# A change to a kernel

A Trainium2 kernel in raw Bass. Each change is traced through the code before it is run; then its result is given, and at the end why.

## The inputs

From the reference program:

~~~python
D_MODEL = 2048
BATCH = 1
SEQ = 256
DEPTH = 1
CHUNK = 64
D_MIX = D_MODEL
D_A = D_MIX // 2
D_B = D_MIX // 4
D_C = D_MIX - D_A - D_B
CONV_A = 3
GMLP_BLOCK = 128
HEADS_B = 4
HEAD_DIM_B = D_B // HEADS_B
CONV_C = 31
D_IN = 3 * D_A + 2 * D_B + 2 * D_C
N_EXPERTS = 32
N_GROUPS = 8
EXPERTS_PER_GROUP = N_EXPERTS // N_GROUPS
TOP_K = 2
D_EXPERT = D_MODEL // 4
MOE_BLOCK = 256
LN_EPS = 1e-5
DEEPNORM_ALPHA = (2 * DEPTH) ** 0.25
DEEPNORM_BETA = (8 * DEPTH) ** -0.25
kernel_name = "hybrid_conv_gmlp_conformer_grouped_moe_deepnorm"
_drawn_inputs = setup_inputs
def setup_inputs(seed: int = 0) -> dict:
    key = jax.random.key(seed)
    ks = jax.random.split(key, 24)
    L, D, E, F = DEPTH, D_MODEL, N_EXPERTS, D_EXPERT
    nrm = lambda k, shape, scale: jax.random.normal(k, shape, jnp.float32) * scale
    return {
        "x": nrm(ks[0], (BATCH, SEQ, D), 1.0),
        "ln_in_g": 1.0 + nrm(ks[1], (D,), 0.02),
        "ln_in_b": nrm(ks[2], (D,), 0.02),
        "w_in": nrm(ks[3], (L, D, D_IN), D ** -0.5),
        "conv_a": nrm(ks[4], (L, CONV_A, D_A), CONV_A ** -0.5),
        "gate_ws": nrm(ks[5], (L, HEADS_B, GMLP_BLOCK, GMLP_BLOCK), GMLP_BLOCK ** -0.5),
        "gate_bs": 1.0 + nrm(ks[6], (L, HEADS_B, GMLP_BLOCK), 0.1),
        "ln_v_g": 1.0 + nrm(ks[7], (L, D_B), 0.02),
        "ln_v_b": nrm(ks[8], (L, D_B), 0.02),
        "conv_c": nrm(ks[9], (L, CONV_C, D_C), CONV_C ** -0.5),
        "conv_c_b": nrm(ks[10], (L, D_C), 0.02),
        "ln_c_g": 1.0 + nrm(ks[11], (L, D_C), 0.02),
        "ln_c_b": nrm(ks[12], (L, D_C), 0.02),
        "w_out": nrm(ks[13], (L, D_MIX, D), DEEPNORM_BETA * D_MIX ** -0.5),
        "ln1_g": 1.0 + nrm(ks[14], (L, D), 0.02),
        "ln1_b": nrm(ks[15], (L, D), 0.02),
        "w_router": nrm(ks[16], (D, E), D ** -0.5),
        "b_router": nrm(ks[17], (E,), 0.01),
        "w1": nrm(ks[18], (L, E, D, F), D ** -0.5),
        "w3": nrm(ks[19], (L, E, D, F), D ** -0.5),
        "w2": nrm(ks[20], (L, E, F, D), DEEPNORM_BETA * F ** -0.5),
        "ln2_g": 1.0 + nrm(ks[21], (L, D), 0.02),
        "ln2_b": nrm(ks[22], (L, D), 0.02),
    }
def setup_inputs(seed=0):
    import zlib
    import numpy as np
    out = dict(_drawn_inputs(seed))
    spreads = {}
    factors = {'ln_v_g': 8.0,
     'ln_v_b': 14.447,
     'conv_c_b': 3.38,
     'ln_c_g': 13.762,
     'ln_c_b': 8.0,
     'ln2_g': 7.641,
     'ln2_b': 7.818}
    for name, (base, spread) in spreads.items():
        noise = np.random.default_rng([zlib.crc32(name.encode()), seed]).standard_normal(out[name].shape)
        drawn = base * np.exp(spread * noise) if base else spread * noise
        out[name] = __import__('jax').numpy.asarray(drawn.astype(out[name].dtype))
    for name, factor in factors.items():
        out[name] = (out[name] * factor).astype(out[name].dtype)
    return out
~~~

## The kernel

This version passes the check below. Parts that the changes do not touch are left out, as marked.

~~~python
from contextlib import ExitStack
import concourse.bass as bass
from concourse import mybir
P = 128
F32 = mybir.dt.float32
F32R = mybir.dt.float32r
I32 = mybir.dt.int32
ALU = mybir.AluOpType
ACT = mybir.ActivationFunctionType
AX_X = mybir.AxisListType.X
EPS = 1e-5
ALPHA = 2.0 ** 0.25
FAR = 1e30
def hybrid_layer(nc, x, ln_in_g, ln_in_b, w_in, conv_a, gate_ws, gate_bs, ln_v_g, ln_v_b,
                 conv_c, conv_c_b, ln_c_g, ln_c_b, w_out, ln1_g, ln1_b, w_router, b_router,
                 w1, w3, w2, ln2_g, ln2_b, out):
    _, SEQ, D = x.shape
    TT = SEQ // P
    KT = D // P
    TAPS_A, D_A = conv_a.shape[1:]
    TAPS_C, D_C = conv_c.shape[1:]
    HEADS = gate_ws.shape[1]
    BLK = gate_ws.shape[2]
    D_B = ln_v_g.shape[1]
    E = w_router.shape[1]
    FE = w1.shape[3]
    FT = FE // P
    CW = 512
    CT = CW // P
    NG, GE = 8, 4
    CAP = 64
    BLOCKS = SEQ // CAP
    PAIRS = E // 2
    NC = D // CW
    N_IN = w_in.shape[2] // CW
    N_OUT = NC
    N_MIX = N_IN + N_OUT
    STEP_UNITS = 12
    SLOTS = 8
    TWO = 2
    HALF = KT // 2
    ROW_A = TAPS_C + 3
    ROWS = ROW_A + 2 * TAPS_A
    PAD_A, PAD_C = TAPS_A - 1, TAPS_C - 1
    assert TT == 2 and BLK == P and D_A == 2 * CW and D_B == D_C == CW and HEADS == CT
    assert TWO * STEP_UNITS % SLOTS == 0 and PAIRS % TWO == 0
    UNIT = 4
    UNITS = KT // UNIT
    U_LEN = UNIT * CW
    UNIT_FLOATS = 2 * U_LEN
    assert UNIT_FLOATS == HALF * CW == TT * D
    N_UNITS = N_MIX * UNITS
    SPLITS = 3
    PRODUCTS = ((0, 0), (0, 1), (1, 0))
    GROUPS = KT // 4
    in_order = [t * GROUPS + q for q in range(GROUPS) for t in range(TT)]
    brought = {g: (e, n) for e, groups in enumerate(((0, 2, 3, 4, 6, 7), (1, 5))) for n, g in enumerate(groups)}
    def pool_lows(u):
        return u - u // UNITS
    B0, C0, XA0 = 0, D_A, 2 * D_A
    U0 = 3 * D_A
    V0, CA0, CG0 = U0 + D_B, U0 + 2 * D_B, U0 + 2 * D_B + D_C
    in_cols = [CA0, CG0, V0, U0] + [c + h * CW for h in range(2) for c in (C0, XA0, B0)]
    N_FIRST = 4
    assert len(in_cols) == N_IN
    with ExitStack() as ctx:
        def sb(name, shape, dt=F32):
            return ctx.enter_context(nc.sbuf_tensor(name, shape, dt))
        def sem(name):
            return ctx.enter_context(nc.semaphore(name))
        def aligned():
            return (nc.sbuf_base + 31) // 32 * 32
        ring_at = aligned()
        ring = sb("ring", [P, SLOTS - 2, UNIT_FLOATS])
        slot0 = sb("slot0", [P, UNIT_FLOATS])
        area_a = sb("area_a", [P, TT, D])
        area_b = sb("area_b", [P, TT, D])
        c_at = aligned()
        area_c = sb("area_c", [P, KT, SEQ])
        area_d = sb("area_d", [P, KT, SEQ])
        area_g = sb("area_g", [P, 2, D])
        psum = ctx.enter_context(nc.psum_tensor("psum", [P, 8, CW], F32))
        raw_bytes = 4 * 2 * UNIT_FLOATS
        w_part = [[nc.alloc_sbuf_tensor_at(f"w_{name}{b}", [P, UNIT, CW], F32R,
                                           offset=ring_at + raw_bytes + 4 * U_LEN * (2 * b + i))
                   for i, name in enumerate(("high", "low"))] for b in range(SPLITS)]
# ... lines 87 to 90 left out
        def raw_unit(u):
            u = u % UNITS
            return ring[:, u // 2, (u % 2) * U_LEN:(u % 2 + 1) * U_LEN].rearrange("p (k c) -> p k c", k=UNIT)
        flat_a = area_a[:].rearrange("p t d -> p (t d)")
        flat_g = area_g[:].rearrange("p t d -> p (t d)")
        def quarter(flat, n):
            return flat[:, n * CT * SEQ:(n + 1) * CT * SEQ]
        plain = quarter(flat_a, 0).rearrange("p (c s) -> p c s", c=CT)
        sigm = quarter(flat_a, 1).rearrange("p (c s) -> p c s", c=CT)
        work = quarter(flat_a, 2).rearrange("p (c s) -> p c s", c=CT)
        v_rows = quarter(flat_a, 3).rearrange("p (k c) -> p k c", k=2)
        u_cm = quarter(flat_g, 0).rearrange("p (c s) -> p c s", c=CT)
        v_tm = quarter(flat_g, 1).rearrange("p (t c) -> p t c", t=TT)
        yc = quarter(flat_g, 2).rearrange("p (c s) -> p c s", c=CT)
        gate_shift = quarter(flat_g, 3)[:, 0:HEADS * BLK].rearrange("p (h i) -> p h i", h=HEADS)
        at = 0
        smalls = []
        for parts, width in ((CT, PAD_C + SEQ), (CT, PAD_A + SEQ), (1, CW), (CT, ROWS), (HEADS, BLK), (HEADS, BLK),
                             (1, P)):
            smalls.append(slot0[:, at:at + parts * width].rearrange("p (c s) -> p c s", c=parts))
            at += parts * width
        assert at <= UNIT_FLOATS
        glu, gated_x, rows_all, chan, ws_raw, ws_t, ln_all = smalls
        ln_rows = ln_all[0:2 * KT, 0, :]
        rows = rows_all[0:ROWS, 0, :]
        ln_chan = sb("ln_chan", [P, 4, KT])
        gain = sb("gain", [P, 2, KT])
        ident = sb("ident", [P, P])
        ones = sb("ones", [P, P])
        mean_w = sb("mean_w", [P, P])
        before = sb("before", [P, P])
        slot_no = sb("slot_no", [P, 2 * TT, CAP])
        group_key = sb("group_key", [P, TT, NG])
        expert_key = sb("expert_key", [P, TT, E])
        b_rt = sb("b_rt", [P, E])
        stats = sb("stats", [P, TT, NC, 6])
        mv = sb("mv", [P, TT, 2])
        rstd = sb("rstd", [P, TT, 4])
        v_stats = sb("v_stats", [P, TT, 6])
        c_rstd = sb("c_rstd", [P, 2, SEQ])
        rank = sb("rank", [P, TT, (BLOCKS + 1) * E])
        gate = sb("gate", [P, TT, (BLOCKS + 1) * E])
        one_hot = sb("one_hot", [P, TT, 2, CAP])
        one_hot_g = sb("one_hot_g", [P, TT, 2, CAP])
        one_hot_gt = sb("one_hot_gt", [P, TT, P])
        overflow = sb("overflow", [P, 1], I32)
        flat_d = area_d[:].rearrange("p k s -> p (k s)")
        y_sb = flat_d[:, 0:NC * CW].rearrange("p (b d) -> p b d", b=NC)
        silu_h, hidden, hidden_2, rt_2 = (flat_d[:, n * CW:(n + 1) * CW] for n in (4, 5, 6, 7))
        hidden_t = hidden_2.rearrange("p (f s) -> p f s", f=FT)
        rt = rt_2.rearrange("p (n w) -> p n w", w=TT * E)
        ln2_scale, ln2_shift = slot0[:, 0:D], slot0[:, D:2 * D]
        router_w = sb("router_w", [P, 2 * KT * E])
        w_rt, w_scaled = (router_w[:, n * KT * E:(n + 1) * KT * E].rearrange("p (k e) -> p k e", k=KT)
                          for n in range(2))
# ... lines 146 to 149 left out
        def slot(m):
            return slots[m % SLOTS].rearrange("p (i k f) -> p i k f", i=2, k=UNIT)
        gathered = area_c[:].rearrange("p k s -> p (k s)")[:, 0:KT * P].rearrange("p (k s) -> p k s", k=KT)
        s_rt, s_g2, s_gain = sem("router_weights_loaded"), sem("ln2_rows_loaded"), sem("gain_loaded")
        s_x = [sem(f"x_loaded{t}") for t in range(TT)]
        s_small, s_ws, s_g, s_vrow, s_out = (
            sem(n) for n in ("rows_loaded", "ws_loaded", "ln_rows_loaded", "v_rows_loaded", "stored"))
        raw_loaded = [sem(f"raw_unit_loaded{i}") for i in range(UNITS)]
        s_ln, ln_turned, ln_chan_ready = sem("ln_rows_loaded_small"), sem("ln_rows_turned"), sem("ln_chan_ready")
        h_cm_ready = [sem(f"h_channel_major_ready{i}") for i in range(2)]
        first_low, in_low_pool = sem("first_low_half_ready"), sem("in_low_pool_ready")
        loaded = [sem(f"expert_unit_loaded{i}") for i in range(SLOTS)]
        high_ready, pool_low, dve_low = sem("high_ready"), sem("pool_low_ready"), sem("dve_low_ready")
        in_high, in_low = sem("in_high_ready"), sem("in_low_ready")
        consts = sem("consts_ready")
        units_done = sem("units_done")
        experts_done = sem("expert_units_done")
        drained = [sem(f"psum_drained{i}") for i in range(3)]
        extra_ready, extra_drained = sem("extra_ready"), sem("extra_drained")
        dve_step = sem("dve_step")
        var_ready, root_ready = sem("var_ready"), sem("root_ready")
        scale_ready, normed, stats_done = sem("norm_scale_ready"), sem("normed"), sem("stats_done")
        h0_ready, vn_ready, conv_c_step = sem("h0_ready"), sem("vn_ready"), sem("conv_c_step")
        z_ready, z_used, y_b_done = sem("z_ready"), sem("z_used"), sem("y_b_done")
        c_mean, c_sq, c_var, c_varused, c_norm, yc_done = (
            sem(n) for n in ("c_mean_ready", "c_squares_ready", "c_var_ready", "c_var_used", "c_normed", "y_c_done"))
        conv_step = sem("conv_a_step")
        x1_ready = sem("scaled_x1_ready")
        w_sums_ready, rows_summed, rows_kept = sem("w_sums_ready"), sem("rows_summed"), sem("rows_kept")
        r_turned, r_kept, logits_fixed = sem("sums_turned"), sem("sums_kept"), sem("logits_fixed")
        logits_ready, probs_ready, picks_ready, ranks_ready = (
            sem(n) for n in ("logits_ready", "probs_ready", "picks_ready", "ranks_ready"))
        flag_ready = sem("flag_ready")
        onehot_ready, gated_ready = sem("onehot_ready"), sem("gated_onehot_ready")
        gather_ready, gather_drained = sem("gather_ready"), sem("gather_drained")
        silu_ready, hidden_ready = sem("silu_ready"), sem("hidden_ready")
        ht_ready, ht_drained = sem("hidden_t_ready"), sem("hidden_t_drained")
        gt_ready, gt_drained = sem("onehot_t_ready"), sem("onehot_t_drained")
        y_ready, y_drained = sem("y_ready"), sem("y_drained")
        comb_ready, comb_added = sem("combined_ready"), sem("combined_added")
        y_out, y_out_scaled, y_out_pool = sem("y_out"), sem("y_out_scaled"), sem("y_out_pool")
        def chunk_psum(n):
            b = 2 * (n % 3)
            return psum[:, b:b + 2, :]
        def channel_psum(n):
            return chunk_psum(n).rearrange("p b (c s) -> p (b c) s", s=SEQ)
        def spread(row):
            return row.partition_broadcast(P)
        block = ctx.enter_context(nc.Block())
        @block.sync
        def _(sp):
            for t in range(TT):
                sp.dma_start(area_a[:, t, :], x[0, t * P:(t + 1) * P, :]).then_inc(s_x[t], 16)
                if t == 0:
                    for r, src in enumerate((ln_in_g, ln_in_b)):
                        sp.dma_start(ln_rows[r * KT:(r + 1) * KT, :],
                                     src.rearrange("(k p) -> k p", p=P)).then_inc(s_ln, 16)
            for u in range(N_UNITS):
                n, q = divmod(u, UNITS)
                if n < N_IN:
                    src = w_in[0][:, in_cols[n]:in_cols[n] + CW]
                else:
                    src = w_out[0][:, (n - N_IN) * CW:(n - N_IN + 1) * CW]
                if u >= UNITS:
                    if u == UNITS:
# ... lines 215 to 217 left out
                    else:
                        sp.wait_ge(dve_low, n)
                sp.dma_start(raw_unit(u), src.rearrange("(q k p) c -> q p k c", q=UNITS, p=P)[q]).then_inc(
                    raw_loaded[q], 16)
                if u == UNITS - 1:
                    sp.dma_start(area_g[:, 0, :], spread(ln_in_g)).then_inc(s_g, 16)
                    sp.dma_start(area_g[:, 1, :], spread(ln_in_b)).then_inc(s_g, 16)
            sp.wait_ge(units_done, UNITS * (N_IN + 1))
            for r, src in enumerate((ln1_g[0], ln1_b[0])):
                sp.dma_start(gain[:, r, :].rearrange("p (q k) -> p q k", q=UNITS),
                             src.rearrange("(q p k) -> p q k", q=UNITS, p=P)).then_inc(s_gain, 16)
            sp.dma_start(area_g[:, 0, :], spread(ln1_g[0])).then_inc(s_g, 16)
            sp.dma_start(area_g[:, 1, :], spread(ln1_b[0])).then_inc(s_g, 16)
            def load_expert_unit(m, j, pair):
                for i in range(2):
                    e = 2 * pair + i
                    if j < 8:
                        src = (w1, w3)[j // 4][0, e].rearrange("(q p k) f -> q p (k f)", q=4, p=P)[j % 4]
                    else:
                        src = w2[0, e].rearrange("(f p) d -> f p d", p=P)[j - 8]
                    sp.dma_start(slots[m % SLOTS].rearrange("p (i r) -> p i r", i=2)[:, i], src).then_inc(
                        loaded[m % SLOTS], 16)
            def unit_used(it, j):
                if j < STEP_UNITS - 1:
                    sp.wait_ge(experts_done, (STEP_UNITS - 1) * it + j + 1)
                else:
                    sp.wait_ge(y_ready, NC * it + NC)
# ... lines 245 to 251 left out
            for m in range(3, SLOTS - 1):
                load_expert_unit(m, m, 0)
            sp.wait_ge(x1_ready, 2 * TT)
            load_expert_unit(SLOTS - 1, SLOTS - 1, 0)
            for m in range(SLOTS, PAIRS * STEP_UNITS):
                unit_used((m - SLOTS) // STEP_UNITS, (m - SLOTS) % STEP_UNITS)
                load_expert_unit(m, m % STEP_UNITS, m // STEP_UNITS)
            def load_ln2_rows():
                for r, src in enumerate((ln2_g[0], ln2_b[0])):
                    sp.dma_start(slot0[:, r * D:(r + 1) * D], spread(src)).then_inc(s_g2, 16)
            sp.wait_ge(flag_ready, 1)
            more = sp.value_load(overflow[0:1, 0:1], min_val=0, max_val=1)
# ... lines 264 to 277 left out
            for t in range(TT):
                for h in range(2):
                    if 2 * t + h < 2 * TT - 1:
                        sp.wait_ge(y_out, 2 * t + h + 1)
                    else:
                        sp.wait_ge(y_out_pool, 1)
                    cols = slice(h * D // 2, (h + 1) * D // 2)
                    sp.dma_start(out[0, t * P:(t + 1) * P, cols], area_b[:, t, cols]).then_inc(s_out, 16)
            sp.wait_ge(s_out, 16 * 2 * TT)
        @block.gpsimd
        def _(pool):
            nc.gpsimd.memset(ones[:], 1.0).then_inc(consts, 1)
            nc.gpsimd.memset(mean_w[:], 1.0 / D_C).then_inc(consts, 1)
            pool.wait_ge(consts, 1)
            nc.gpsimd.affine_select(out=ident[:], in_=ones[:], compare_op=ALU.is_equal, fill=0.0, base=0,
                                    pattern=[[-1, P]], channel_multiplier=1).then_inc(consts, 1)
            nc.gpsimd.affine_select(out=before[:], in_=ones[:], compare_op=ALU.is_gt, fill=0.0, base=0,
                                    pattern=[[1, P]], channel_multiplier=-1).then_inc(consts, 1)
            nc.gpsimd.iota(slot_no[:], pattern=[[0, 2 * TT], [1, CAP]], base=0, channel_multiplier=0,
                           allow_small_or_imprecise_dtypes=True).then_inc(consts, 1)
            nc.gpsimd.iota(group_key[:], pattern=[[0, TT], [-1, NG]], base=NG, channel_multiplier=0,
                           allow_small_or_imprecise_dtypes=True).then_inc(consts, 1)
            nc.gpsimd.iota(expert_key[:], pattern=[[0, TT], [-1, E]], base=E, channel_multiplier=0,
                           allow_small_or_imprecise_dtypes=True).then_inc(consts, 1)
            nc.gpsimd.memset(glu[:, :, 0:PAD_C], 0.0).then_inc(consts, 1)
            nc.gpsimd.memset(gated_x[:, :, 0:PAD_A], 0.0).then_inc(consts, 1)
            pool.wait_ge(consts, 9)
            nc.gpsimd.memset(ws_t[P // 2:P, :, 0:BLK // 2], 0.0).then_inc(consts, 1)
            def input_low(k):
                pool.wait_ge(in_high, TT * k + 1)
                tiles = slice(4 * k, 4 * k + 4)
                nc.gpsimd.tensor_tensor(in_part[1][:, tiles, 0:P], area_d[:, tiles, 0:P],
                                        in_part[0][:, tiles, 0:P].bitcast(F32), ALU.subtract).then_inc(in_low_pool, 1)
            input_low(0)
            for u in range(N_UNITS):
                if u == 1:
                    for k in range(1, GROUPS):
                        input_low(k)
                if u % UNITS < UNITS - 1:
                    pool.wait_ge(high_ready, u + 1)
                    high, low = w_part[u % SPLITS]
                    tiles = slice(0, UNIT // 2 if u == 0 else UNIT)
                    nc.gpsimd.tensor_tensor(low[:, tiles], raw_unit(u)[:, tiles], high[:, tiles].bitcast(F32),
                                            ALU.subtract).then_inc(pool_low, 1)
            pool.wait_ge(normed, 2 * TT * 2 + 1)
            pool.wait_ge(s_g2, 16 * 2)
            last = area_b[:, TT - 1, D // 2:]
            nc.gpsimd.tensor_tensor(last, last, ln2_scale[:, D // 2:], ALU.mult).then_inc(y_out_scaled, 1)
            pool.wait_ge(y_out_scaled, 1)
            nc.gpsimd.tensor_tensor(last, last, ln2_shift[:, D // 2:], ALU.add).then_inc(y_out_pool, 1)
        CONSTS = 10
        @block.tensor
        def _(pe):
            pe.wait_ge(consts, CONSTS)
            def turn_rows(ready, t):
                for g in range(KT // 4):
                    if g % 2 == 0:
                        pe.wait_ge(ready, 2 * t + g // 2 + 1)
                    for j in range(4):
                        k = 4 * g + j
                        mm = pe.transpose(psum[:, 4 * t + g, j * P:(j + 1) * P],
                                          area_b[:, t, k * P:(k + 1) * P], ident[:])
                    mm.then_inc(extra_ready, 1)
            pe.wait_ge(s_ln, 16 * 2)
            pe.transpose(psum[:, 7, 0:2 * KT], ln_rows, ident[0:2 * KT, 0:2 * KT]).then_inc(ln_turned, 1)
            turn_rows(normed, 0)
            pe.wait_ge(ln_chan_ready, 1)
            turn_rows(normed, 1)
            def unit(u):
                pe.wait_ge(high_ready, u + 1)
                if u == 0:
                    pe.wait_ge(first_low, 1)
                if u % UNITS < UNITS - 1:
                    pe.wait_ge(pool_low, pool_lows(u + 1))
                else:
                    pe.wait_ge(dve_low, u // UNITS + 1)
                return w_part[u % SPLITS]
            def channels(n):
# ... lines 356 to 358 left out
                for q in range(UNITS):
                    w = unit(UNITS * n + q)
                    if n == 0:
                        pe.wait_ge(in_high, TT * (q + 1))
                        pe.wait_ge(in_low_pool, q + 1)
                        pe.wait_ge(in_low, q + 1)
                    for k in range(UNIT):
                        kk = UNIT * q + k
                        for c in range(CT):
                            for a, b in PRODUCTS:
# ... lines 369 to 372 left out
            def tokens(n):
# ... lines 374 to 376 left out
                for q in range(UNITS):
                    w = unit(UNITS * n + q)
                    if n == N_IN:
                        pe.wait_ge(in_high, TT * KT // 4 + q + 1)
                        pe.wait_ge(in_low, GROUPS + q + 1)
                    for k in range(UNIT):
                        kk = UNIT * q + k
                        for t in range(TT):
# ... lines 385 to 428 left out
            def turn_sums(c):
# ... lines 430 to 436 left out
                for t in range(TT):
                    for j in range(CT):
                        at = c * CW + j * P
                        mm = pe.transpose(psum[:, 6 + t, j * P:(j + 1) * P], area_a[:, t, at:at + P], ident[:])
                    mm.then_inc(r_turned, 1)
            def logits(c):
                if c == 0:
                    pe.wait_ge(drained[2], 4)
                pe.wait_ge(r_kept, TT * (c + 1))
                for j in range(CT):
                    k = CT * c + j
                    for t in range(TT):
                        mm = pe.matmul(psum[:, 4, t * E:(t + 1) * E], area_d[:, k, t * P:(t + 1) * P],
                                       w_scaled[:, k, :], start=k == 0 and t == 0, stop=k == KT - 1,
                                       skip_group_check=True)
                return mm
            tokens(N_IN)
            tokens(N_IN + 1)
            turn_sums(0)
            tokens(N_IN + 2)
            turn_sums(1)
            logits(0)
            tokens(N_IN + 3)
            turn_sums(2)
            logits(1)
            logits(2)
            turn_sums(3)
            logits(3).then_inc(logits_ready, 1)
            pe.wait_ge(picks_ready, 1)
            picks = rt[:, 5, :].rearrange("p (t e) -> p t e", t=TT)
            pe.matmul(psum[:, 1, 0:E], before[:], picks[:, 0, :], start=True, stop=True)
            pe.matmul(psum[:, 1, E:2 * E], ones[:], picks[:, 0, :], start=True, stop=False)
            pe.matmul(psum[:, 1, E:2 * E], before[:], picks[:, 1, :], start=False, stop=True)
            pe.matmul(psum[:, 1, 2 * E:3 * E], ones[:], picks[:, 0, :], start=True, stop=False)
            pe.matmul(psum[:, 1, 2 * E:3 * E], ones[:], picks[:, 1, :], start=False, stop=True).then_inc(ranks_ready, 1)
            def gather(it, g):
                for j in range(4):
                    for t in range(TT):
                        mm = pe.matmul(psum[:, 2 + g % 2, j * P:(j + 1) * P],
                                       area_b[:, t, g * CW:(g + 1) * CW].rearrange("p (s k) -> p k s", k=UNIT)[:, j, :],
                                       one_hot[:, t].rearrange("p i s -> p (i s)"),
                                       start=t == 0, stop=t == TT - 1)
                mm.then_inc(gather_ready, 1)
            def arrived(i2, s, j):
                n = STEP_UNITS * s + j
                fills = TWO * STEP_UNITS // SLOTS
                pe.wait_ge(loaded[n % SLOTS], 32 * fills * i2 + 32 * (n // SLOTS + 1))
                return n
            def combine(it, c):
                if c < 2:
                    pe.wait_ge(y_drained, NC * it + 2 * c + 2)
                    if c == 0:
                        pe.wait_ge(gt_drained, it + 1)
                else:
                    pe.wait_ge(comb_added, NC * it + c - 1)
                for t in range(TT):
                    mm = pe.matmul(psum[:, 4 + 2 * (c % 2) + t, :], one_hot_gt[:, t, :], y_sb[:, c, :],
                                   start=True, stop=True)
                mm.then_inc(comb_ready, 1)
            def step(i2, s, behind, ahead):
                it = TWO * i2 + s
                for j in range(2 * UNITS):
# ... lines 499 to 504 left out
                    w = slot(arrived(i2, s, j))
                    for k in range(UNIT):
                        kk = UNIT * (j % UNITS) + k
                        for i in range(2):
                            mm = pe.matmul(psum[i * CAP:(i + 1) * CAP, j // UNITS, :],
# ... lines 510 to 568 left out
                pe.nop()
            with pe.Else():
                pe.nop()
        @block.scalar
        def _(act):
            act.dma_start(rows[0:TAPS_C, :], conv_c[0]).then_inc(s_small, 16)
            for r, src in enumerate((conv_c_b, ln_c_g, ln_c_b)):
                act.dma_start(rows[TAPS_C + r:TAPS_C + r + 1, :], src).then_inc(s_small, 16)
            for h in range(2):
                act.dma_start(rows[ROW_A + h * TAPS_A:ROW_A + (h + 1) * TAPS_A, :],
                              conv_a[0][:, h * CW:(h + 1) * CW]).then_inc(s_small, 16)
            act.dma_start(ws_raw[:], gate_ws[0].rearrange("h i j -> i h j")).then_inc(s_ws, 16)
            act.dma_start(b_rt[:], spread(b_router)).then_inc(s_vrow, 16)
            act.dma_start(w_rt, w_router.rearrange("(k p) e -> p k e", p=P)).then_inc(s_rt, 16)
            def root(n, t):
                act.wait_ge(var_ready, n)
                act.activation(rstd[:, t, 1], rstd[:, t, 0], ACT.Sqrt).then_inc(root_ready, 1)
            def normalise_tile(n, t):
                act.wait_ge(scale_ready, TT * n + t + 1)
                for h in range(2):
                    cols = slice(h * D // 2, (h + 1) * D // 2)
                    act.activation(area_b[:, t, cols], area_a[:, t, cols], ACT.Identity,
                                   scale=rstd[:, t, 2:3], bias=rstd[:, t, 3:4]).then_inc(normed, 1)
            def high(u):
                act.wait_ge(raw_loaded[u % UNITS], 16 * (u // UNITS + 1))
                if u >= SPLITS:
                    act.wait_ge(units_done, u - SPLITS + 1)
                act.activation(w_part[u % SPLITS][0][:], raw_unit(u), ACT.Copy).then_inc(high_ready, 1)
            def input_plain(g):
                t, k = divmod(4 * g, KT)
                act.wait_ge(extra_ready, g + 1)
                for j in range(4):
                    ins = act.activation(area_d[:, k + j, t * P:(t + 1) * P], psum[:, g, j * P:(j + 1) * P],
                                         ACT.Identity, scale=ln_chan[:, 0, k + j:k + j + 1],
                                         bias=ln_chan[:, 1, k + j:k + j + 1])
                ins.then_inc(h_cm_ready[1], 1)
            def input_high(g):
                t, k = divmod(4 * g, KT)
                e, n = brought[g]
                act.wait_ge(h_cm_ready[e], n + 1)
                at = slice(k, k + 4), slice(t * P, (t + 1) * P)
                act.activation(in_part[0][:, at[0], at[1]], area_d[:, at[0], at[1]], ACT.Copy).then_inc(in_high, 1)
            root(1, slice(0, 1))
            normalise_tile(0, 0)
            act.wait_ge(ln_turned, 1)
            act.activation(ln_chan[:, 0:2], psum[:, 7, 0:2 * KT].rearrange("p (r k) -> p r k", r=2),
                           ACT.Copy).then_inc(ln_chan_ready, 1)
            for r, src in enumerate((ln1_g[0], ln1_b[0])):
                act.dma_start(ln_rows[r * KT:(r + 1) * KT, :],
                              src.rearrange("(k p) -> k p", p=P)).then_inc(s_ln, 16)
            act.wait_ge(ln_chan_ready, 1)
            input_plain(1)
# ... lines 621 to 628 left out
            def load_rows():
                act.wait_ge(h0_ready, 2 * TT)
                act.dma_start(v_rows[:, 0, :], spread(ln_v_g[0])).then_inc(s_vrow, 16)
                act.dma_start(v_rows[:, 1, :], spread(ln_v_b[0])).then_inc(s_vrow, 16)
                act.dma_start(gate_shift, spread(gate_bs[0])).then_inc(s_vrow, 16)
            def keep_small():
                act.wait_ge(extra_ready, TT * KT // 4 + 1)
                act.activation(chan[:], psum[:, 6, 0:CT * ROWS].rearrange("p (c r) -> p c r", c=CT),
                               ACT.Copy).then_inc(extra_drained, 1)
                act.activation(ln_chan[:, 2:4], psum[:, 6, CT * ROWS:CT * ROWS + 2 * KT].rearrange(
                    "p (r k) -> p r k", r=2), ACT.Copy).then_inc(extra_drained, 1)
                act.wait_ge(extra_ready, TT * KT // 4 + 2)
                wsp = psum[:, 7, :].rearrange("p (h i) -> p h i", h=HEADS)
                act.activation(ws_t[0:P // 2], wsp[0:P // 2], ACT.Copy)
                act.activation(ws_t[P // 2:P, :, BLK // 2:], wsp[P // 2:P, :, BLK // 2:],
                               ACT.Copy).then_inc(extra_drained, 1)
# ... lines 645 to 673 left out
            def keep_sums(c):
                for t in range(TT):
                    act.wait_ge(r_turned, TT * c + t + 1)
                    act.activation(area_d[:, CT * c:CT * (c + 1), t * P:(t + 1) * P],
                                   psum[:, 6 + t, :].rearrange("p (j s) -> p j s", j=CT),
                                   ACT.Copy).then_inc(r_kept, 1)
# ... lines 680 to 707 left out
            def keep_gathered(it, groups):
                for g in groups:
                    act.wait_ge(gather_ready, 4 * it + g + 1)
                    for k in range(4 * g, 4 * g + 4):
                        ins = act.activation(gathered[:, k, :], psum[:, 2 + g % 2, k % 4 * P:(k % 4 + 1) * P],
                                             ACT.Identity, scale=gain[:, 0, k:k + 1], bias=gain[:, 1, k:k + 1])
                    ins.then_inc(gather_drained, 1)
            def keep_y(it):
                for c in range(NC):
                    act.wait_ge(y_ready, NC * it + c + 1)
                    act.activation(y_sb[:, c, :], psum[:, 4 + c, :], ACT.Copy).then_inc(y_drained, 1)
# ... lines 719 to 746 left out
            act.activation(area_b[:, TT - 1, D // 2:], area_a[:, TT - 1, D // 2:], ACT.Identity,
                           scale=rstd[:, TT - 1, 2:3], bias=rstd[:, TT - 1, 3:4]).then_inc(normed, 1)
        @block.vector
        def _(dve):
            v = nc.vector
            steps = [0]
            def link(ins):
                steps[0] += 1
                ins.then_inc(dve_step, 1)
                dve.wait_ge(dve_step, steps[0])
            def variance(t):
                v.tensor_scalar(rstd[:, t, 0], mv[:, t, 1], EPS, None, ALU.add).then_inc(var_ready, 1)
            def inverse_root(n, t):
                dve.wait_ge(root_ready, n)
                link(v.reciprocal(rstd[:, t, 2], rstd[:, t, 1]))
            def norm_scale(n, one):
                inverse_root(n, one)
                v.scalar_tensor_tensor(out=rstd[:, one, 3], in0=mv[:, one, 0], scalar=-1.0, in1=rstd[:, one, 2],
                                       op0=ALU.mult, op1=ALU.mult).then_inc(scale_ready, one.stop - one.start)
            def scale_shift(ready):
                dve.wait_ge(s_g, 32)
                for t in range(TT):
                    for h in range(2):
                        cols = slice(h * D // 2, (h + 1) * D // 2)
                        dst = area_b[:, t, cols]
                        dve.wait_ge(normed, 2 * t + h + 1)
                        link(v.tensor_tensor(dst, dst, area_g[:, 0, cols], ALU.mult))
                        v.tensor_tensor(dst, dst, area_g[:, 1, cols], ALU.add).then_inc(ready, 1)
            for t in range(TT):
                dve.wait_ge(s_x[t], 16)
# ... lines 777 to 784 left out
            def input_low(q):
                tiles = slice(4 * q, 4 * q + 4)
                dve.wait_ge(in_high, TT * (q + 1))
                v.tensor_tensor(in_part[1][:, tiles, P:SEQ], area_d[:, tiles, P:SEQ],
                                in_part[0][:, tiles, P:SEQ].bitcast(F32), ALU.subtract).then_inc(in_low, 1)
            def input_plain(g):
                t, k = divmod(4 * g, KT)
                dve.wait_ge(extra_ready, g + 1)
                for j in range(4):
                    ins = v.tensor_scalar(area_d[:, k + j, t * P:(t + 1) * P],
                                          psum[:, g, j * P:(j + 1) * P], ln_chan[:, 0, k + j:k + j + 1],
                                          ln_chan[:, 1, k + j:k + j + 1], ALU.mult, ALU.add)
                ins.then_inc(h_cm_ready[0], 1)
# ... lines 798 to 801 left out
            v.tensor_tensor(w_part[0][1][:, tiles], raw_unit(0)[:, tiles], w_part[0][0][:, tiles].bitcast(F32),
                            ALU.subtract).then_inc(first_low, 1)
            input_low(0)
            for g in (6, 7):
# ... lines 806 to 809 left out
            def low(n):
                u = UNITS * n + UNITS - 1
                dve.wait_ge(high_ready, u + 1)
                high, rest = w_part[u % SPLITS]
                v.tensor_tensor(rest[:], raw_unit(u), high[:].bitcast(F32), ALU.subtract).then_inc(dve_low, 1)
            def glu_product():
                dve.wait_ge(drained[0], 1)
                dve.wait_ge(drained[1], 1)
                dve.wait_ge(consts, CONSTS)
                dve.wait_ge(extra_drained, 3)
                link(v.tensor_tensor(glu[:, :, PAD_C:], plain, sigm, ALU.mult))
# ... lines 821 to 835 left out
            def v_statistics():
                dve.wait_ge(units_done, 3 * UNITS)
                for t in range(TT):
                    link(v.bn_stats(v_stats[:, t, :], v_ps[:, t, :]))
                    link(v.bn_aggr(mv[:, t, :], v_stats[:, t:t + 1, :]))
                variance(slice(0, TT))
            def v_normalise():
                inverse_root(3, slice(0, TT))
                link(v.tensor_scalar(v_tm[:, 0, :], v_ps[:, 0, :], mv[:, 0, 0:1], rstd[:, 0, 2:3],
                                     ALU.subtract, ALU.mult))
                v.tensor_scalar(v_tm[:, 1, :], v_ps[:, 1, :], mv[:, 1, 0:1], rstd[:, 1, 2:3],
                                ALU.subtract, ALU.mult).then_inc(drained[2], 1)
                dve.wait_ge(drained[2], 1)
                dve.wait_ge(s_vrow, 16 * 4)
                link(v.tensor_tensor(v_tm, v_tm, v_rows[:, 0:1, :].to_broadcast([P, TT, CW]), ALU.mult))
                v.tensor_tensor(v_tm, v_tm, v_rows[:, 1:2, :].to_broadcast([P, TT, CW]),
                                ALU.add).then_inc(vn_ready, 1)
            def gate_b():
                dve.wait_ge(z_ready, 1)
                z = psum[:, 6:8, :].rearrange("p b (h s) -> p (b h) s", s=SEQ)
                link(v.tensor_tensor(work[:, :, 0:P], z[:, :, 0:P], gate_shift, ALU.add))
                v.tensor_tensor(work[:, :, P:SEQ], z[:, :, P:SEQ], gate_shift, ALU.add).then_inc(z_used, 1)
                dve.wait_ge(z_used, 1)
                dve.wait_ge(drained[0], 2)
                v.tensor_tensor(area_d[:, 8:12, :], work, u_cm, ALU.mult).then_inc(y_b_done, 1)
            def norm_c_difference():
                dve.wait_ge(c_mean, 1)
                mean = psum[:, 6:7, 0:SEQ].to_broadcast([P, CT, SEQ])
                link(v.tensor_tensor(yc, yc, mean, ALU.subtract))
                v.tensor_tensor(sigm, yc, yc, ALU.mult).then_inc(c_sq, 1)
            def norm_c():
                dve.wait_ge(c_var, 1)
                v.tensor_scalar(c_rstd[:, 0, :], psum[:, 7, 0:SEQ], EPS, None, ALU.add).then_inc(c_varused, 1)
                dve.wait_ge(root_ready, 4)
                link(v.reciprocal(c_rstd[:, 0, :], c_rstd[:, 1, :]))
                v.tensor_tensor(yc, yc, c_rstd[:, 0:1, :].to_broadcast([P, CT, SEQ]), ALU.mult).then_inc(c_norm, 1)
            def router_weights():
                dve.wait_ge(s_rt, 16)
                for dst, r in ((w_scaled, 2), (w_rt, 3)):
                    by = ln_chan[:, r, :].unsqueeze(2).to_broadcast([P, KT, E])
                    link(v.tensor_tensor(dst, w_rt, by, ALU.mult))
                link(v.tensor_reduce(w_sums[:, 0, :], w_scaled.rearrange("p k e -> p e k"), AX_X, ALU.add))
                v.tensor_reduce(w_sums[:, 1, :], w_rt.rearrange("p k e -> p e k"), AX_X,
                                ALU.add).then_inc(w_sums_ready, 1)
# ... lines 880 to 900 left out
            def gate_a(a):
                n = N_FIRST + 3 * a + 2
                dve.wait_ge(units_done, UNITS * (n + 1))
                v.tensor_tensor(area_d[:, CT * a:CT * (a + 1), :], work, channel_psum(n),
                                ALU.mult).then_inc(drained[0], 1)
            def low_output(q):
                dve.wait_ge(in_high, TT * KT // 4 + q + 1)
                tiles = slice(4 * q, 4 * q + 4)
                v.tensor_tensor(in_part[1][:, tiles, :], area_d[:, tiles, :], in_part[0][:, tiles, :].bitcast(F32),
                                ALU.subtract).then_inc(in_low, 1)
            def residual(n):
                dve.wait_ge(units_done, UNITS * (n + 1))
                cols = slice((n - N_IN) * CW, (n - N_IN + 1) * CW)
                for t in range(TT):
                    ins = v.scalar_tensor_tensor(out=area_a[:, t, cols], in0=area_b[:, t, cols], scalar=ALPHA,
                                                 in1=chunk_psum(n)[:, t, :], op0=ALU.mult, op1=ALU.add)
                    if t < TT - 1:
                        link(ins)
                ins.then_inc(drained[n % 3], 1)
                dve.wait_ge(drained[n % 3], n // 3 + 1)
                for t in range(TT):
                    link(v.bn_stats(stats[:, t, n - N_IN, :], area_a[:, t, cols]))
            low(0)
            low(1)
# ... lines 925 to 941 left out
            gate_a(0)
            low(8)
            norm_c()
            router_weights()
            low(9)
            conv_a_half(1)
            dve.wait_ge(units_done, UNITS * N_IN)
            low_output(0)
            gate_a(1)
            for q in range(1, UNITS):
                low_output(q)
            low(10)
            for n in range(N_IN, N_MIX):
                if n < N_MIX - 1:
                    low(n + 1)
                residual(n)
            for t in range(TT):
                link(v.bn_aggr(mv[:, t, :], stats[:, t]))
            variance(slice(0, TT))
            norm_scale(5, slice(0, TT))
            dve.wait_ge(scale_ready, TT * 2)
            def tile(n):
                return rt[:, n, :]
            def t2(ap, w=E):
                return ap.rearrange("p (t e) -> p t e", t=TT)
            probs, sel, val, pick1, pick2, picks, tmp, small = (tile(n) for n in range(8))
            dve.wait_ge(rows_kept, 1)
            for t in range(TT):
                link(v.scalar_tensor_tensor(out=logit_bias[:, t * E:(t + 1) * E], in0=logit_rows[:, 0, :],
                                            scalar=rstd[:, t, 3:4], in1=logit_rows[:, 1, :],
                                            op0=ALU.mult, op1=ALU.add))
            dve.wait_ge(logits_ready, 1)
            for t in range(TT):
                ins = v.scalar_tensor_tensor(out=small[:, t * E:(t + 1) * E], in0=psum[:, 4, t * E:(t + 1) * E],
                                             scalar=rstd[:, t, 2:3], in1=logit_bias[:, t * E:(t + 1) * E],
                                             op0=ALU.mult, op1=ALU.add)
                if t < TT - 1:
                    link(ins)
            ins.then_inc(logits_fixed, 1)
            dve.wait_ge(probs_ready, 1)
            link(v.tensor_tensor(t2(sel), t2(probs), b_rt[:].unsqueeze(1).to_broadcast([P, TT, E]), ALU.add))
            s4 = sel.rearrange("p (g e) -> p g e", e=GE)
            q = tmp.rearrange("p (n g) -> p n g", n=4)
# ... lines 985 to 993 left out
            link(v.tensor_tensor(q[:, 0, :], r[:, 0, :], r[:, 3, :], ALU.add))
            best = rstd[:, :, 0]
            def first_largest(dst, scores, key, width, scratch):
                s3 = scores.rearrange("p (t e) -> p t e", t=TT)
                d3 = dst.rearrange("p (t e) -> p t e", t=TT)
                c3 = scratch.rearrange("p (t e) -> p t e", t=TT)
                wide = [P, TT, width]
                link(v.tensor_reduce(best, s3, AX_X, ALU.max))
                link(v.tensor_tensor(c3, s3, best.unsqueeze(2).to_broadcast(wide), ALU.is_equal))
                link(v.tensor_tensor(c3, c3, key, ALU.mult))
                link(v.tensor_reduce(best, c3, AX_X, ALU.max))
                link(v.tensor_tensor(d3, c3, best.unsqueeze(2).to_broadcast(wide), ALU.is_equal))
# ... lines 1006 to 1018 left out
            def block_ranks(b):
                link(v.tensor_scalar(rank[:, :, b * E:(b + 1) * E], t2(tmp), -1.0 - CAP * b, None, ALU.add))
            def place(it):
                now = rank[:, :, bass.ds(2 * it, 2)].unsqueeze(3).to_broadcast([P, TT, 2, CAP])
                v.tensor_tensor(one_hot[:], slot_no[:].rearrange("p (t i) s -> p t i s", t=TT), now,
                                ALU.is_equal).then_inc(onehot_ready, 1)
# ... lines 1025 to 1027 left out
            for b in range(1, BLOCKS + 1):
                block_ranks(b)
            v.tensor_scalar(overflow[:], best[:, 0:1], float(CAP), None, ALU.is_gt).then_inc(flag_ready, 1)
            dve.wait_ge(normed, 2 * TT * 2)
            sums = rstd
            for i, pick in enumerate((pick1, pick2)):
                link(v.tensor_tensor(tmp, pick, probs, ALU.mult))
# ... lines 1035 to 1043 left out
            def gate_slots(it, behind):
                dve.wait_ge(onehot_ready, it + 1)
                if behind:
                    dve.wait_ge(gt_ready, it)
                now = gate[:, :, bass.ds(2 * it, 2)].unsqueeze(3).to_broadcast([P, TT, 2, CAP])
                v.tensor_tensor(one_hot_g[:], one_hot[:], now, ALU.mult).then_inc(gated_ready, 1)
            def place_ahead(it):
                dve.wait_ge(gather_ready, 4 * it + 4)
                dve.wait_ge(gated_ready, it + 1)
                place(it + 1)
            def hide(it):
                dve.wait_ge(silu_ready, it + 1)
                dve.wait_ge(experts_done, (STEP_UNITS - 1) * it + 2 * UNITS)
                v.tensor_tensor(hidden, silu_h, psum[:, 1, :], ALU.mult).then_inc(hidden_ready, 1)
            def add_combined(it, done):
                for c in range(NC):
                    dve.wait_ge(comb_ready, NC * it + c + 1)
                    cols = slice(c * CW, (c + 1) * CW)
                    at = 4 + 2 * (c % 2)
                    v.tensor_tensor(area_a[:, 0, cols], area_a[:, 0, cols], psum[:, at, :], ALU.add)
                    v.tensor_tensor(area_a[:, 1, cols], area_a[:, 1, cols], psum[:, at + 1, :],
                                    ALU.add).then_inc(comb_added, 1)
                    if done:
                        dve.wait_ge(comb_added, NC * it + c + 1)
                        v.bn_stats(stats[:, 0, c, :], area_a[:, 0, cols])
                        v.bn_stats(stats[:, 1, c, :], area_a[:, 1, cols]).then_inc(stats_done, 1)
            dve.wait_ge(s_g, 32 * 2)
            for t in range(TT):
                for h in range(2):
                    cols = slice(h * D // 2, (h + 1) * D // 2)
                    link(v.scalar_tensor_tensor(out=area_a[:, t, cols], in0=area_b[:, t, cols], scalar=ALPHA,
                                                in1=area_g[:, 0, cols], op0=ALU.mult, op1=ALU.mult))
                    v.scalar_tensor_tensor(out=area_a[:, t, cols], in0=area_g[:, 1, cols], scalar=ALPHA,
                                           in1=area_a[:, t, cols], op0=ALU.mult, op1=ALU.add).then_inc(x1_ready, 1)
            dve.wait_ge(x1_ready, 2 * TT)
            for it in range(PAIRS):
                gate_slots(it, it > 0)
                if it < PAIRS - 1:
                    place_ahead(it)
                if it > 0:
                    add_combined(it - 1, False)
                hide(it)
            add_combined(PAIRS - 1, True)
            dve.wait_ge(stats_done, NC)
            more = dve.value_load(overflow[0:1, 0:1], min_val=0, max_val=1)
            with dve.If(more > 0):
                dve.wait_ge(gather_ready, 4 * PAIRS)
                place(PAIRS)
                with dve.Fori(PAIRS, BLOCKS * PAIRS) as it:
                    gate_slots(it, True)
                    place_ahead(it)
                    hide(it)
                    add_combined(it, True)
                dve.wait_ge(stats_done, NC * (PAIRS * (BLOCKS - 1) + 1))
            with dve.Else():
                dve.nop()
            for t in range(TT):
                link(v.bn_aggr(mv[:, t, :], stats[:, t]))
            variance(slice(0, TT))
            dve.wait_ge(s_g2, 16 * 2)
            for m in range(2 * TT - 1):
                t, h = divmod(m, 2)
                cols = slice(h * D // 2, (h + 1) * D // 2)
                link(v.scalar_tensor_tensor(out=area_b[:, t, cols], in0=area_a[:, t, cols], scalar=mv[:, t, 0:1],
                                            in1=ln2_scale[:, cols], op0=ALU.subtract, op1=ALU.mult))
                if m == 0:
                    norm_scale(6, slice(0, TT))
                v.scalar_tensor_tensor(out=area_b[:, t, cols], in0=area_b[:, t, cols], scalar=rstd[:, t, 2:3],
                                       in1=ln2_shift[:, cols], op0=ALU.mult, op1=ALU.add).then_inc(y_out, 1)
_INS = ["x", "ln_in_g", "ln_in_b", "w_in", "conv_a", "gate_ws", "gate_bs", "ln_v_g", "ln_v_b", "conv_c",
        "conv_c_b", "ln_c_g", "ln_c_b", "w_out", "ln1_g", "ln1_b", "w_router", "b_router", "w1", "w3", "w2",
        "ln2_g", "ln2_b"]
def kernel(**inputs):
# ... lines 1117 to 1122 left out
    for name in _INS:
        a = _np.ascontiguousarray(inputs[name])
        arrays[f"in_{name}_dram"] = a
        args.append(nc.dram_tensor(f"in_{name}_dram", a.shape, _mybir.dt.from_np(a.dtype), kind="ExternalInput").ap())
    shape = inputs["x"].shape
    args.append(nc.dram_tensor("out_0_dram", shape, _mybir.dt.float32, kind="ExternalOutput").ap())
# ... lines 1129 to 1132 left out
~~~

## The check

Each version is built for the chip and then run in the instruction-level simulator with its race detector on. The run must end, and the outputs must be finite and agree with the reference within bounds. A version can fail by a data race, a semaphore race, a deadlock, NaN or inf, wrong values, a read of memory that it has not written, or a refusal by the build. The simulator fills memory that was never written with NaN and refuses most reads of bytes that still belong to an earlier tile.

## Change 1, to the kernel above

~~~diff
--- before.py
+++ after.py
@@ -473,7 +473,7 @@
                 for j in range(4):
                     for t in range(TT):
                         mm = pe.matmul(psum[:, 2 + g % 2, j * P:(j + 1) * P],
-                                       area_b[:, t, g * CW:(g + 1) * CW].rearrange("p (s k) -> p k s", k=UNIT)[:, j, :],
+                                       area_b[:, t, (4 * g + j) * P:(4 * g + j + 1) * P],
                                        one_hot[:, t].rearrange("p i s -> p (i s)"),
                                        start=t == 0, stop=t == TT - 1)
                 mm.then_inc(gather_ready, 1)
@@ -587,7 +587,11 @@
                 act.wait_ge(scale_ready, TT * n + t + 1)
                 for h in range(2):
                     cols = slice(h * D // 2, (h + 1) * D // 2)
-                    act.activation(area_b[:, t, cols], area_a[:, t, cols], ACT.Identity,
+                    src, dst = area_a[:, t, cols], area_b[:, t, cols]
+                    if n == 1:
+                        src = src.rearrange("p (q s k) -> p q k s", s=P, k=UNIT)
+                        dst = dst.rearrange("p (q k s) -> p q k s", s=P, k=UNIT)
+                    act.activation(dst, src, ACT.Identity,
                                    scale=rstd[:, t, 2:3], bias=rstd[:, t, 3:4]).then_inc(normed, 1)
             def high(u):
                 act.wait_ge(raw_loaded[u % UNITS], 16 * (u // UNITS + 1))
@@ -1071,8 +1075,11 @@
             for t in range(TT):
                 for h in range(2):
                     cols = slice(h * D // 2, (h + 1) * D // 2)
-                    link(v.scalar_tensor_tensor(out=area_a[:, t, cols], in0=area_b[:, t, cols], scalar=ALPHA,
-                                                in1=area_g[:, 0, cols], op0=ALU.mult, op1=ALU.mult))
+                    natural = "p (q s k) -> p q s k"
+                    link(v.scalar_tensor_tensor(
+                        out=area_a[:, t, cols].rearrange(natural, s=P, k=UNIT),
+                        in0=area_b[:, t, cols].rearrange("p (q k s) -> p q s k", s=P, k=UNIT), scalar=ALPHA,
+                        in1=area_g[:, 0, cols].rearrange(natural, s=P, k=UNIT), op0=ALU.mult, op1=ALU.mult))
                     v.scalar_tensor_tensor(out=area_a[:, t, cols], in0=area_g[:, 1, cols], scalar=ALPHA,
                                            in1=area_a[:, t, cols], op0=ALU.mult, op1=ALU.add).then_inc(x1_ready, 1)
             dve.wait_ge(x1_ready, 2 * TT)
~~~

### Trace

**1. The hunks.**
- Hunk 1, `gather` on TensorE: the stationary operand changes from the strided view `area_b[:, t, g*CW:(g+1)*CW].rearrange("p (s k) -> p k s", k=UNIT)[:, j, :]` to the contiguous `area_b[:, t, (4*g+j)*P:(4*g+j+1)*P]`. PSUM banks `2 + g % 2`, flags and `gather_ready` are untouched.
- Hunk 2, `normalise_tile` on ScalarE: for `n == 1`, source `area_a` is viewed as `(q s k) -> q k s` and destination `area_b` as `(q k s) -> q k s`. `scale_ready` and `normed` are untouched.
- Hunk 3, VectorE, first x1 instruction: `area_a` and `area_g[:, 0]` are viewed as `(q s k) -> q s k`, `area_b` as `(q k s) -> q s k`.
- No instruction, wait or increment is added or removed.

**2. Constants.** D = 2048, KT = 16, TT = 2, CW = 512, UNIT = 4, P = 128. One half `cols` is 1024 columns, so q = 1024 / (128·4) = 2 in every new view.

**3. Which call has n == 1?** The call itself is left out (ScalarE lines 680 to 707 or 719 to 746), so the number is fixed from counts.
- `norm_scale(n, one)` adds `one.stop - one.start` to `scale_ready`. `norm_scale(5, slice(0, TT))` is followed by `dve.wait_ge(scale_ready, TT * 2)`, so the input norm takes the count to 2 and norm 1 takes it to 4.
- `normalise_tile(n, t)` waits for `TT * n + t + 1`: n = 0 gives 1 and 2, n = 1 gives 3 and 4.
- `normed` rises by 2 per call. VectorE waits `normed >= 2 * TT * 2` = 8, which is four calls: (0,0), (0,1), (1,0), (1,1). Pool waits for 9, the lone last activation.
- So n = 1 is the norm after the mixer, and the input norm that `turn_rows` and `scale_shift` read keeps its natural layout.

**4. What hunk 2 writes.** Within half h, element (q, k, s) is read at `area_a` column 1024h + 512q + 4s + k and written at `area_b` column 1024h + 512q + 128k + s.
- h=0, q=0, k=0, s=0: 0 goes to 0. With s=1: 4 goes to 1. With k=1, s=0: 1 goes to 128.
- h=0, q=1, k=2, s=5: 512+22 = 534 goes to 512+256+5 = 773.
- h=1, q=1, k=3, s=127: 2047 goes to 2047.
- The map is a bijection inside each 512-column block, so all 1024 columns of the half are written once and nothing outside is touched. Both views have shape [128, 2, 4, 128]. Scale and bias are per partition (`rstd[:, t, 2:3]`, `rstd[:, t, 3:4]`), so column order does not affect values.

**5. Does `gather` read the same values?** The old operand for (g, j), column s, was channel 512g + 4s + j. The new operand reads column (4g+j)·128 + s = 512g + 128j + s. With g = 2h + q and k = j, step 4 puts channel 512g + 4s + j there.
- g=0, j=1, s=0: column 128 holds channel 1; the old view gave 0·4+1 = 1.
- g=1, j=2, s=5: column 6·128+5 = 773 holds channel 534; the old view gave 512+20+2 = 534.
- g=3, j=3, s=127: column 2047 holds channel 2047.
- The PSUM contents are equal, so `gain[:, 0, k]`, loaded as `"(q p k) -> p q k"` (channel 512q + 4p + k), and `w1`/`w3`, loaded as `"(q p k) f"`, still match. The operand is [128, 128] fp32 in SBUF, highest column 2047.

**6. Does hunk 3 undo the permutation?** Element (q, s, k): `out` and `in1` address column 512q + 4s + k; `in0` addresses 512q + 128k + s, which holds channel 512q + 4s + k.
- h=0, q=1, s=5, k=2: `in0` column 773, gain column 534, written to `area_a` column 534.
- `area_a` comes out in natural order, so the unchanged second instruction (`area_g[:, 1, cols]`, `area_a[:, t, cols]`) and `add_combined` line up. All three views are [128, 2, 128, 4].

**7. Other readers of `area_b` while permuted?**
- `residual` reads `area_b` before norm 1, while it holds the input norm.
- `turn_sums` transposes `area_a`, and `logits` reads `area_d`; neither sees the new layout.
- The final loop writes `out=area_b[:, t, cols]` from `in0=area_a` in natural order for m = 0, 1, 2; the last ScalarE activation writes the fourth quarter from `area_a[:, TT-1, D//2:]`. The stores wait on `y_out` and `y_out_pool`, so the permuted data is overwritten before it leaves.
- Parts of `step`, `tokens` and `turn_sums` are left out; the printed lines show only `gather` and the x1 instruction reading `area_b` in this window.

**8. Ordering.** Could a permuted access cross a boundary that a semaphore guards? The permutation stays within 512-column blocks, so each instruction's byte set (tile t, half h, 4096 bytes per partition) equals the old one.
- ScalarE write of `area_b`, VectorE read: `dve.wait_ge(normed, 2 * TT * 2)` stands ahead of the x1 loop and covers all four halves. The same wait covers ScalarE's read of `area_a` before VectorE overwrites it.
- ScalarE overwrite of `area_b` after `residual`'s reads: `act.wait_ge(scale_ready, TT * n + t + 1)`; each `residual` instruction is linked or followed by `dve.wait_ge(drained[n % 3], ...)`, ahead of `norm_scale(5, ...)`.
- `gather(it, g)`: the four operands j = 0..3 together span columns 512g to 512g+511, the same block as before. Its waits are left out, but any wait that covered the block covers the new slices.
- VectorE same-engine read after write: the first x1 instruction is still wrapped in `link`.

**9. Operand legality.** The Trainium skill, "SBUF — State Buffer", states that a compute operand takes its partitions from dim 0 alone and encodes the rest as step and count pairs, and warns that later dims must stay in the row. Dim 0 is unchanged, and the free steps in elements are:
- ScalarE source 512, 1, 4; destination 512, 128, 1 (contiguous).
- VectorE `out` and `in1` 512, 4, 1 (contiguous); `in0` 512, 1, 128.
- Each is three free dims, within the row and far under the 16-bit step bound of 32768. All are fp32 SBUF, element aligned, starting at partition 0, so both VectorE inputs start in one quadrant.
- The Trainium skill's page on DVE scalar operands says the layout `s3s3d3_tt`, with three 3-D patterns, carries no immediate, and this instruction has `scalar=ALPHA`. Whether `scalar_tensor_tensor` is then limited to two free dims per operand, the Trainium skill does not say. `in0` with steps 512, 1, 128 cannot merge into two: 512 is not 128·1, and 1 is not 4·128. The other `scalar_tensor_tensor` calls printed use at most one free dim, so they settle nothing. This remains a possible build refusal, not a shown one.

**10. Weighing.** The values agree by steps 4 to 6, footprints and semaphore counts are unchanged, and every byte read has a writer. No race, hang or wrong value follows from the printed lines. The one open risk is a refusal of the three-dim `in0` in hunk 3. The riskiest new access is that permuted read of `area_b`, ordered by `dve.wait_ge(normed, 2 * TT * 2)` and matched by the `(q k s)` destination view in `normalise_tile`. The version is expected to pass, with a build refusal as the likeliest alternative.

Verdict before the run: it passes the check (chance of passing: 66 in 100).

### Result

The version was refused by the build.

~~~text
AssertionError: scalar_tensor_tensor: in0 lowers to [[4096, 128], [512, 2], [1, 128], [128, 4]], which has 3 free dimensions of more than one element; the compiler back end takes at most two besides the partition dimension (contiguous dimensions merge: slice or rearrange the operand so that they do, or issue one scalar_tensor_tensor per outer index) (the compiler back end: "ScalarTensorTensor instruction requires 2D or 3D inputs")
  line 1136, in kernel: hybrid_layer(nc, *args)
  line 753, in hybrid_layer: @block.vector
  line 1079, in _: link(v.scalar_tensor_tensor(
~~~

## Trying a fix

Step 9 names this refusal. The message's `[512, 2]`, `[1, 128]`, `[128, 4]` are the q, s, k of `in0` in hunk 3, against a limit of two free dimensions. The repair can drop q by issuing one instruction per 512-column block, keeping the permuted layout.

~~~diff
--- before.py
+++ after.py
@@ -1076,9 +1076,11 @@
                 for h in range(2):
                     cols = slice(h * D // 2, (h + 1) * D // 2)
-                    natural = "p (q s k) -> p q s k"
-                    link(v.scalar_tensor_tensor(
-                        out=area_a[:, t, cols].rearrange(natural, s=P, k=UNIT),
-                        in0=area_b[:, t, cols].rearrange("p (q k s) -> p q s k", s=P, k=UNIT), scalar=ALPHA,
-                        in1=area_g[:, 0, cols].rearrange(natural, s=P, k=UNIT), op0=ALU.mult, op1=ALU.mult))
+                    natural = "p (s k) -> p s k"
+                    for start in range(cols.start, cols.stop, CW):
+                        part = slice(start, start + CW)
+                        link(v.scalar_tensor_tensor(
+                            out=area_a[:, t, part].rearrange(natural, k=UNIT),
+                            in0=area_b[:, t, part].rearrange("p (k s) -> p s k", k=UNIT), scalar=ALPHA,
+                            in1=area_g[:, 0, part].rearrange(natural, k=UNIT), op0=ALU.mult, op1=ALU.mult))
                     v.scalar_tensor_tensor(out=area_a[:, t, cols], in0=area_g[:, 1, cols], scalar=ALPHA,
                                            in1=area_a[:, t, cols], op0=ALU.mult, op1=ALU.add).then_inc(x1_ready, 1)
~~~

Each `in0` now has free dimensions `[1, 128]` and `[128, 4]`, within the limit, while `out` and `in1` are contiguous. The two blocks cover the same 1024 columns, both are linked before the shift instruction, and `x1_ready` still rises once per half. The four extra `dve_step` increments are counted by `link`. The remaining risk is a later refusal of the ScalarE views of three free dimensions, which the build had traced without complaint before reaching VectorE. Chance of passing: 88 in 100.

The patched version passed the check.

The run confirms that two-dimensional operands are accepted, that the values agree, and that the ScalarE views of three free dimensions build; the patched version was not run on a chip. The patch cures the fault for the check and keeps all three hunks' layout. It gives up one instruction per half for two. The `link` on the first block also makes the second wait for it, though they share no columns. No other printed `scalar_tensor_tensor` needs mending.

## Why change 1 failed

The deciding rule comes from the build's message: `scalar_tensor_tensor` takes at most two free dimensions of more than one element, counted after contiguous ones merge. Two dimensions merge only where the outer step equals the inner step times the inner count. Before the change these lines passed the plain slice `area_b[:, t, cols]`, which has one free dimension.

On a chip. The build refuses this version, so no program exists and nothing reaches a chip.

The trace in hindsight. Step 9 reached the operand and its steps correctly: "`in0` with steps 512, 1, 128 cannot merge into two". It left the limit for this instruction open, and step 10 resolved the doubt in favour of a pass. The general encoding that step 9 checked bounds the layout, not what one instruction accepts.

The printed code gave no precedent for the new operand. Every other printed `scalar_tensor_tensor` takes operands with at most one free dimension, and the view [P, TT, 2, CAP] in `place` goes to `tensor_tensor`, a different instruction. With race, hang and values closed, this open item should have weighed more in the forecast. The column arithmetic of steps 4 to 6 holds, and the patched version, which keeps the permuted layout, passed with it. No second fault showed.

To carry over. When a change gives `scalar_tensor_tensor` a new view, list step and count for each free dim of every operand, leave out those with a count of one, and merge those of nonzero step where the outer step equals inner step times inner count. More than two left in any one operand means the build refuses the instruction.
